# A change to a kernel

A Trainium2 kernel in raw Bass for eight cores. Each change is traced through the code before it is run; then its result is given, and at the end why.

## The inputs

From the reference program:

~~~python
D_MODEL = 1024
BATCH = 1
SEQ = 2048
DEPTH = 1
CHUNK = 64
PLE_DIM = 256
EPS = 1e-6
NEG = -1e30
MLA_HEADS = 4
MLA_NOPE = 128
MLA_ROPE = 64
MLA_V = 128
MLA_Q_RANK = 256
MLA_KV_RANK = 128
MLA_WIDTH = MLA_HEADS * MLA_V
ROPE_THETA = 10000.0
Q_BLOCK = 128
SWA_HEADS = 8
SWA_KV_HEADS = 2
SWA_GROUP = SWA_HEADS // SWA_KV_HEADS
SWA_HEAD_DIM = 64
SWA_WIDTH = SWA_HEADS * SWA_HEAD_DIM
WINDOW = 128
WINDOW_CHUNKS = WINDOW // CHUNK
MIX_WIDTH = MLA_WIDTH + SWA_WIDTH
REL_BUCKETS = 32
REL_MAX_DIST = 128
SPLIT_SIZES = (
    MLA_Q_RANK,
    MLA_KV_RANK,
    MLA_ROPE,
    MLA_WIDTH,
    SWA_WIDTH,
    SWA_KV_HEADS * SWA_HEAD_DIM,
    SWA_KV_HEADS * SWA_HEAD_DIM,
    SWA_WIDTH,
)
IN_WIDTH = sum(SPLIT_SIZES)
kernel_name = "hybrid_mla_swa_sink_chunk_causal_layer"
_drawn_inputs = setup_inputs
def setup_inputs(seed: int = 0) -> dict:
    key = jax.random.key(seed)
    ks = jax.random.split(key, 20)
    f32 = jnp.float32
    def nrm(k, shape, fan_in):
        return jax.random.normal(k, shape, f32) * (fan_in ** -0.5)
    def gain(k, shape):
        return 1.0 + 0.05 * jax.random.normal(k, shape, f32)
    return {
        "x": jax.random.normal(ks[0], (BATCH, SEQ, D_MODEL), f32),
        "p": jax.random.normal(ks[1], (DEPTH, BATCH, SEQ, PLE_DIM), f32),
        "pre_norm": gain(ks[2], (DEPTH, D_MODEL)),
        "w_in": nrm(ks[3], (DEPTH, D_MODEL, IN_WIDTH), D_MODEL),
        "mla_q_norm": gain(ks[4], (DEPTH, MLA_Q_RANK)),
        "mla_w_uq": nrm(ks[5], (DEPTH, MLA_Q_RANK, MLA_HEADS * (MLA_NOPE + MLA_ROPE)), MLA_Q_RANK),
        "mla_kv_norm": gain(ks[6], (DEPTH, MLA_KV_RANK)),
        "mla_w_ukv": nrm(ks[7], (DEPTH, MLA_KV_RANK, MLA_HEADS * (MLA_NOPE + MLA_V)), MLA_KV_RANK),
        "swa_sinks": 0.5 * jax.random.normal(ks[8], (DEPTH, SWA_HEADS), f32),
        "w_out": nrm(ks[9], (DEPTH, MIX_WIDTH, D_MODEL), MIX_WIDTH),
        "post_norm": gain(ks[10], (DEPTH, D_MODEL)),
        "ple_proj": nrm(ks[11], (DEPTH, PLE_DIM, D_MODEL), PLE_DIM),
        "ple_norm": gain(ks[12], (DEPTH, D_MODEL)),
        "ple_gate": nrm(ks[13], (DEPTH, D_MODEL, D_MODEL), D_MODEL),
        "rel_bias": 0.1 * jax.random.normal(ks[14], (REL_BUCKETS, SWA_HEADS), f32),
    }
def setup_inputs(seed=0):
    import zlib
    import numpy as np
    out = dict(_drawn_inputs(seed))
    spreads = {}
    factors = {'mla_q_norm': 3.071, 'swa_sinks': 51.526, 'ple_norm': 3.121, 'rel_bias': 3.537}
    for name, (base, spread) in spreads.items():
        noise = np.random.default_rng([zlib.crc32(name.encode()), seed]).standard_normal(out[name].shape)
        drawn = base * np.exp(spread * noise) if base else spread * noise
        out[name] = __import__('jax').numpy.asarray(drawn.astype(out[name].dtype))
    for name, factor in factors.items():
        out[name] = (out[name] * factor).astype(out[name].dtype)
    return out
~~~

## The kernel

This version passes the check below. Parts that the changes do not touch are left out, as marked.

~~~python
from contextlib import ExitStack
import numpy as np
import concourse.bass as bass
from concourse import mybir
ALU = mybir.AluOpType
ACT = mybir.ActivationFunctionType
AX = mybir.AxisListType
F32 = mybir.dt.float32
F32R = mybir.dt.float32r
CORES = 8
P = 128
D = 1024
# ... lines 13 to 19 left out
SLOTS = S // CH // CORES
# ... lines 21 to 28 left out
RANK = 128
QT = Q_RANK // P
LAT = RANK + ROPE
# ... lines 32 to 53 left out
STEPS = """
    lat 0, lat 1, lat 2, lat 3, bias, sum 0, sum 1, sum 2, sum 3, lat 4, lat 5, rstd_turn, lat 6, lat 7, lat 8, lat 9, lat 10, lat 11, lat 12,
    lat 13, cq 0, lat 14, cq 1, lat 15, cq_sum, rope 0, rope 1, nope 0, nope 1, k 0, qlat 0, qlat 1, qs 0, qs 1, qs 2,
    qs 3, gs 0, v 0, sws 0, gs 1, sws 1, v_turn, gs 2, swt 0, sws 2, gs 3, sws 3, swt 1, gm 0, swo 0, swo 1, swt 2, kt 0,
    gm 1, kt 1, kp 0, gm 2, swo 2, swt 3, kt 2, kp 1, swo 3, score 0 0 0, gm 3, kt 3, score 0 1 0, kp 2, score 1 0 0,
# ... lines 59 to 68 left out
    z 2 1 1, z 2 1 2, z 3 1 0, z 3 1 1, z 3 1 2, z 4 0 0, z 5 0 0, z 6 0 0, z 7 0 0, z 4 0 1, z 5 0 1, z 6 0 1, z 7 0 1,
    z 4 1 0, z 5 1 0, z 6 1 0, z 7 1 0, z 4 1 1, z 5 1 1, z 6 1 1, z 7 1 1, z 4 1 2, z 5 1 2, z 6 1 2, z 7 1 2,
"""
def pe_plan():
    steps = [step.split() for step in STEPS.split(",") if step.strip()]
    return [(kind, *map(int, at)) for kind, *at in steps]
def weights_of(step):
    kind = step[0]
    if kind in ("cq", "k", "v", "qs", "gs", "gm"):
        return [step]
    return {"rope": [("uq_rope", 0)], "nope": [("uq_nope", 0)], "y": [("out", *step[1:2])], "z": [("gate", *step[1:2])],
            "e": [("proj", 0), ("proj", 1)]}.get(kind, [])
PLAN = pe_plan()
W_TILES = list(dict.fromkeys(w for step in PLAN for w in weights_of(step)))
W_AT = {w: n for n, w in enumerate(W_TILES)}
LAST_USE = {w: step for step in PLAN for w in weights_of(step)}
W_SLOT = [n % W_RING for n in range(W_AT["proj", 0])] + [4, 5]
W_SLOT += [W_SPARE] + [W_SLOT[W_AT["out", k]] for k in Y_FIRST[:-1]]
W_SLOT += [W_SLOT[W_AT["out", Y_FIRST[-1]]], 6, 7] + [W_SLOT[W_AT["out", k]] for k in Y_LAST] + [4]
W_BEFORE = [max([m for m in range(n) if W_SLOT[m] == W_SLOT[n]], default=None) for n in range(len(W_TILES))]
W_TURN = [sum(W_SLOT[m] == W_SLOT[n] for m in range(n)) for n in range(len(W_TILES))]
PE_US = {"bias": 0.4, "sum": 0.25, "lat": 2.2, "rstd_turn": 0.45, "cq": 2.6, "k": 5.2, "v": 5.2, "cq_sum": 1.5, "qs": 2.6, "v_turn": 0.45,
         "rope": 1.3, "nope": 1.3, "sws": 0.9, "qlat": 0.7, "gs": 2.6, "gm": 2.6, "swt": 0.45, "swo": 0.65, "kt": 0.45,
         "kp": 0.45, "score": 1.1, "turn": 0.45, "mul": 0.65, "bc": 0.25, "uv": 0.65, "y": 0.65, "e": 1.3, "h_turn": 0.45,
         "z": 0.65}
START, LAT_US = 6.7, 2.5
AFTER = {
    "bias": [(16.0, "bias_load"), (1.5, "bias_store"), (0.5, "bias_copy")],
    "lat": [(0.2, "lat_copy"), (1.2, "lat_sum"), (2.6, "latent_square")],
    "cq": [(0, "cq_high"), (0.9, "cq_low")],
    "cq_sum": [(0.0, "q_mean"), (0.5, "q_rstd"), (2.5, "q_scale")],
    "k": [(0.0, "kw_high"), (0.9, "kw_low")],
    "v": [(0, "v_copy")],
    "v_turn": [(0.0, "vw_high"), (0.9, "vw_low")],
    "qs": [(1, "q_win_high"), (2.8, "q_win_low")],
    "rope": [(0, "q_rope"), (1.9, "rope_high"), (2.6, "rope_low")],
    "nope": [(0, "nope_high"), (1.2, "nope_low")],
    "qlat": [(0.2, "qlat_high"), (1.9, "qlat_low")],
    "gs": [(2.0, "gate_tanh"), (2.9, "gate")],
    "gm": [(0.2, "gate_tanh"), (0.2, "gate")],
    "sws": [(0, "win_scores"), (3.5, "win_exps"), (5.4, "win_inverse"), (5.7, "win_normalise")],
    "swt": [(0.2, "win_turn_high"), (0.9, "win_turn_low")],
    "swo": [(1.0, "win_gate"), (1.9, "win_high"), (2.7, "win_low")],
    "kt": [(0.0, "kt_high"), (0.6, "kt_low")],
    "kp": [(0, "kp_high"), (1.6, "kp_low")],
    "turn": [(0, "turn_high"), (0, "turn_low")],
    "bc": [(0.0, "gate_scale")],
    "uv": [(0.0, "uv_gate"), (0.7, "uv_high"), (1.4, "uv_low")],
    "h_turn": [(0, "h_high"), (0.6, "h_low")],
}
BEFORE = {
    "lat": [(9.0, "load_x"), (0.6, "x_square"), (-0.8, "x_sum"), (6.5, "x_high"), (3.5, "x_low")],
    "weights": [(11.3, "load_w"), (5.0, "w_high"), (3.6, "w_low")],
}
HIGH_ON_VECTOR = [("gate", 0)]
LOADED_EARLIER = {("out", Y_LAST[0]): 10.0}
# ... lines 125 to 131 stand in the diff
    parts, now, start, end, read, bank_read = [], START, {}, {}, {}, {}
    def add(time, kind, *at):
        parts.append((time, len(parts), (kind, *at)))
    def ready(step):
        kind, at = step[0], step[1:]
        if step == ("cq", 0):
            return end["rstd_turn",] + OWN_EVERY * (KT // 2 - 1) + OWN_PARTS[-1][0] + 1.5
        if kind == "score":
            return read["kp", at[0]]
        if kind == "turn":
            return max(read["score", at[0], r, (2 * at[1] + 1) // BT] for r in range(2))
        if kind == "bc":
            return read["score", at[0], 1, at[0]] + 1.2
        if kind == "h_turn":
            return end["y", Y_LAST[-1], at[0], at[1]] + 5.5
        if kind == "z":
            return read["h_turn", at[1], at[0] // 4]
        needs = {"swt": ("sws", *at), "swo": ("swt", *at), "mul": ("turn", *at), "qlat": ("nope", *at), "rope": ("cq", 1),
                 "v_turn": ("v", 0), "sws": ("qs", 3), "uv": ("mul", SLOTS - 1, 2 * SLOTS - 1)}
        return read[needs[kind]] if kind in needs else 0.0
    for step in PLAN:
        kind = step[0]
        item = {"mul": ("o", *step[1:2]), "y": ("y", *step[2:]), "z": ("z", *step[2:])}.get(kind, step)
        item = ("sums",) if kind == "sum" else item
        bank, first = banks.at[item][0], item not in bank_read
        now = max(now, ready(step), bank_read.get(bank, 0.0) if first else 0.0)
        start[step], end[step] = now, now + (LAT_US if kind == "lat" else PE_US[kind])
        add(now, *step)
        now = end[step]
        for late, part in AFTER.get(kind, []):
            add(now + late, part, *(step if part in ("gate_tanh", "gate") else step[1:]))
        read[step] = now + AFTER.get(kind, [(0.0,)])[-1][0] + 0.7
        if kind == "score":
            _, s, r, b = step
            add(now, "score_max", *step[1:])
            if b == s:
                for c in range(s + 1):
                    read["score", s, r, c] = now + 1.4 + 0.65 * (c + 1)
                    bank_read[banks.at["score", s, r, c][0]] = read["score", s, r, c]
                add(now + 1.2, "exps", s, r)
                if r:
                    add(now + 1.5 + 0.65 * (s + 1), "row_sums", s)
                    add(now + 1.6 + 0.65 * (s + 1), "inv_wide", s)
        if step == ("sum", SLOTS - 1):
            add(now, "own_mean")
            add(now + 0.3, "own_rstd")
            add(now + 1.6, "rstd_wide")
        if kind == "rstd_turn":
            for j in range(KT // 2):
                for late, part in OWN_PARTS:
                    add(now + OWN_EVERY * j + late, part, j)
        if kind == "mul" and step == ("mul", *key_pairs(step[1])[-1]):
            add(now, "o_high", step[1])
            add(now + 0.5, "o_low", step[1])
            read[step] = now + 1.2
        if kind == "y" and step[1] == Y_LAST[-1]:
            _, _, t, half = step
# ... lines 189 to 232 left out
    for b, late in enumerate(V_LOW):
        add(start["score", 0, 0, 0] + late, "v_low", b)
# ... lines 235 to 263 left out
def f32(ap):
    return ap.bitcast(F32)
# ... lines 266 to 268 left out
        self.uses, self.turns, self.at = [0] * len(tensors), {}, {}
# ... lines 270 to 274 left out
        self.at[item] = (bank, self.uses[bank])
# ... lines 276 to 285 left out
    def full(self, item):
        return self.full_sem(item), self.fulls[item]
# ... lines 288 to 294 left out
def layer(nc, a):
    with ExitStack() as ctx:
# ... lines 297 to 308 left out
        (x_lo, x_raw, x_hi, w_lat, q_win, kw_hi, kw_lo, vw_hi, vw_lo, _, w_end_raw, x_own, e_tok, ht_hi, ht_lo, w_end_lo,
         w_end_hi, k_hi, k_lo, v_lo, v_hi, k_rot, k_rot_lo) = overlay(
# ... lines 311 to 318 left out
            [("k_hi", [P, S], F32R), ("k_lo", [P, S], F32R), ("v_lo", [P, NT, P], F32R), ("v_hi", [P, NT, P], F32R),
# ... lines 320 to 337 left out
        _, w_spare_raw, turned, w_spare_lo, w_spare_hi, latent = overlay(
            [("last_turned", [P, 2, BANK], F32R), ("w_spare_raw", [P, D], F32)],
            [("turned", [P, 2, BANK], F32R), ("w_spare_lo", [P, D], F32R), ("w_spare_hi", [P, D], F32R)],
            [("latent", [P, NT, LAT], F32)])
# ... lines 342 to 360 left out
        inv_wide = sb("inv_wide", [P, 2, P])
# ... lines 362 to 379 left out
        banks = Banks([ctx.enter_context(nc.psum_tensor(f"bank{i}", [P, BANK], F32)) for i in range(8)],
                      [sem(f"bank_full{i}") for i in range(8)], [sem(f"bank_free{i}") for i in range(8)])
# ... lines 382 to 409 left out
        (mean_x_done, eps_c_done, mean_c_done, inv_c_done, latent_scaled, v_hi_done, v_lo_done, k_rot_step, k_rope_done,
         k_hi_done, k_rot_done, win_biased, win_max_step, win_exp_done, win_sink_done, win_inv_step, win_scaled, win_turn_hi_done,
         win_gated, win_hi_done, masked_max, max_step, sum_step, inv_wide_done, turn_hi_done, mul_done,
         ol_hi_done, uv_gated, uv_hi_done) = \
            (sem(n) for n in (
                "mean_x_done", "eps_c_done", "mean_c_done", "inv_c_done", "latent_scaled", "v_hi_done", "v_lo_done",
# ... lines 416 to 456 left out
        def win_sums(i, e):
            return banks["swo", i][e * DH:(e + 1) * DH, :].rearrange("p (h e q) -> p h e q", h=PAIRS, e=2)[:, :, e, :]
# ... lines 459 to 466 left out
        def block_of(b):
            return slice(b * BT, (b + 1) * BT)
# ... lines 469 to 483 left out
        def _(sp):
# ... lines 485 to 494 left out
            def load_w(n):
                if W_BEFORE[n] is not None:
                    sp.wait_ge(*w_used(W_BEFORE[n]))
                elif W_SLOT[n] == W_SPARE:
                    sp.wait_ge(v_lo_done, SLOTS)
# ... lines 500 to 541 left out
            sp.dma_start(ident[:, :], a["eye"]).then_inc(ident_here, 16)
            for n in range(X_SLOTS):
                load_x(SLOTS + n)
            sp.dma_start(q_gain[:, :], a["q_gain"]).then_inc(gains_here, 16)
            sp.dma_start(kv_gain[:, :], a["kv_gain"]).then_inc(gains_here, 16)
            run({"load_x": lambda n: load_x(n) if n >= X_SLOTS + SLOTS else None, "load_w": load_w, "bias_store": bias_store, "bias_load": bias_load,
                 "load_constants": load_constants, "load_row": load_row, "load_p": load_p, "load_gains": load_gains, "load_own": load_own,
                 "store": store})
            sp.wait_ge(stored, 16 * len(Z_PIECES))
        @block.gpsimd
        def _(pool):
            def power(out, src, done):
                nc.gpsimd.tensor_tensor(out, src, minus_half[:, :].to_broadcast(list(src.shape)), ALU.pow).then_inc(done, 1)
            def widen(ap, n):
                return ap.to_broadcast([P, n])
            def own_rstd():
                pool.wait_ge(*banks.free(("sums",)))
                power(rstd_s[:, :], others(mean_x_eps)[:, :, 0], rstd_s_done)
            def mask():
                pool.wait_ge(*banks.full(("lat", NT - 1)))
                pool.dma_start(k_rot_lo[ROPE:ROPE + SLOTS, :], a["mask"]).then_inc(mask_here, 16)
            def q_rstd():
                pool.wait_ge(*banks.free(("cq_sum",)))
                power(q_rms[:, :], q_mean_sq[:, :], q_rms_done)
            def block_norms(b):
                at = block_of(b)
                rest = slice(b * BT + 1, (b + 1) * BT)
                pool.wait_ge(*banks.free(("sums",)))
                pool.wait_ge(row_squared, (b + 1) * (BT - 1))
                pool.wait_ge(latent_squared, SLOTS + (b + 1) * (BT - 1))
                nc.gpsimd.tensor_tensor(mean_x_eps[:, rest], mean_x[:, rest], widen(eps[:, :], BT - 1), ALU.add).then_inc(mean_x_done, 1)
                pool.wait_ge(mean_x_done, b + 1)
                nc.gpsimd.tensor_tensor(eps_c[:, at], mean_x_eps[:, at], widen(eps[:, :], BT), ALU.mult).then_inc(eps_c_done, 1)
                power(rstd_x[:, at], mean_x_eps[:, at], k_rot_step)
                pool.wait_ge(eps_c_done, b + 1)
                nc.gpsimd.tensor_tensor(mean_c_eps[:, at], mean_c[:, at], eps_c[:, at], ALU.add).then_inc(mean_c_done, 1)
                pool.wait_ge(mean_c_done, b + 1)
                power(inv_c[:, at], mean_c_eps[:, at], inv_c_done)
            def key_rope(b):
                at = block_of(b)
                rot = latent[:, at, RANK:LAT]
                two = lambda ap: ap.rearrange("p t (a d) -> p t a d", a=2)
                cos, sin = (key_rotary[:, at, i:i + 1, :] for i in range(2))
                if b == 0:
                    pool.wait_ge(rotary_here, 32)
                pool.wait_ge(k_rot_step, 4 * b + 1)
                nc.gpsimd.tensor_tensor(k_norm[:, :, :], rot, rstd_x[:, at].rearrange("p (t b) -> p t b", b=1)
                                        .to_broadcast([P, BT, ROPE]), ALU.mult).then_inc(k_rot_step, 1)
                pool.wait_ge(k_rot_step, 4 * b + 2)
                nc.gpsimd.tensor_tensor(two(rot), two(k_norm[:, :, :]), cos.to_broadcast([P, BT, 2, HALF]), ALU.mult)\
                  .then_inc(k_rot_step, 1)
                nc.gpsimd.tensor_tensor(two(k_swap[:, :, :]), two(k_norm[:, :, :]), sin.to_broadcast([P, BT, 2, HALF]), ALU.mult)\
                  .then_inc(k_rot_step, 1)
                pool.wait_ge(k_rot_step, 4 * b + 4)
                nc.gpsimd.tensor_tensor(rot[:, :, 0:HALF], rot[:, :, 0:HALF], k_swap[:, :, HALF:ROPE], ALU.subtract)\
                  .then_inc(k_rope_done, 1)
# ... lines 598 to 603 stand in the diff
                                        .to_broadcast([P, PAIRS, P]), ALU.mult).then_inc(win_scaled, 1)
            def widen_inverse(s):
                pool.wait_ge(sum_step, 2 * s + 2)
                if s:
                    pool.wait_ge(*banks.full(("bc", s - 1)))
                nc.gpsimd.tensor_copy(inv_wide[:, :, :], row_inv[:, 2 * s:2 * s + 2].rearrange("p (r b) -> p r b", b=1)
                                      .to_broadcast([P, 2, P])).then_inc(inv_wide_done, 1)
            def token_rstd(n, squared, count, limit, done):
                one = slice(n, n + 1)
                pool.wait_ge(squared, count)
                nc.gpsimd.tensor_tensor(mean[:, one], halves[:, n, 0:1], halves[:, n, 1:2], ALU.add).then_inc(norm_step, 1)
                pool.wait_ge(norm_step, norm_count[0] + 1)
                nc.gpsimd.tensor_tensor(mean_eps[:, one], mean[:, one], limit[:, :], ALU.add).then_inc(norm_step, 1)
                pool.wait_ge(norm_step, norm_count[0] + 2)
                norm_count[0] += 2
                power(rstd[:, one], mean_eps[:, one], done)
            norm_count = [0]
            nc.gpsimd.memset(ones[:, :], 1.0).then_inc(consts_set, 1)
            pool.dma_start(onehot[:, :], a["buckets"]).then_inc(bias_tables_here, 16)
            pool.dma_start(rel[:, :], a["rel_bias"]).then_inc(bias_tables_here, 16)
            nc.gpsimd.memset(minus_half[:, :], -0.5).then_inc(consts_set, 1)
            nc.gpsimd.memset(eps[:, :], EPS).then_inc(consts_set, 1)
            nc.gpsimd.memset(eps4[:, :], 4 * EPS).then_inc(consts_set, 1)
            pool.wait_ge(consts_set, 4)
            pool.dma_start(q_rot_hi[ROPE:ROPE + SLOTS, :, :, :], a["slot_of"]).then_inc(mask_here, 16)
# ... lines 629 to 635 stand in the diff
        def _(act):
            def copy(out, src, done, scale=1.0):
                nc.scalar.activation(out, src, ACT.Copy, scale=scale).then_inc(done, 1)
            def lat_gain(k):
                if k == 0:
                    act.wait_ge(gain_here, 16)
                act.wait_ge(lat_here[k // 2], 16)
                copy(w_lat_raw[:, k, :], w_lat_raw[:, k, :], lat_gained, gain[:, k:k + 1])
            def lat_high(half):
                act.wait_ge(lat_gained, (half + 1) * KT // 2)
                copy(w_lat[:, k_half(half), 0:LAT], w_lat_raw[:, k_half(half), :], lat_hi_done)
            def x_high(n):
                i = SPLIT.index(n)
                act.wait_ge(*x_arrived(n))
                if i >= HI_SLOTS:
                    act.wait_ge(*banks.full(("lat", SPLIT[i - HI_SLOTS])))
                copy(x_hi[:, i % HI_SLOTS], x_tile(n), x_hi_done)
            def bias_copy():
                act.wait_ge(*banks.full(("bias",)))
                nc.scalar.activation(by_distance[:, :], banks["bias",][0:SWA_HEADS, 0:SPAN], ACT.Copy)\
                  .then_inc(banks.free_sem(("bias",)), 1)
            def lat_copy(n):
                act.wait_ge(*banks.full(("lat", n)))
                if n >= 2:
                    act.wait_ge(latent_squared, n - 1)
                if n in WHOLE:
                    copy(latent[:, TILES[n], :], banks["lat", n][:, 0:LAT], banks.free_sem(("lat", n)))
                else:
                    copy(lat_low[:, n % 2, :], banks["lat", n][:, LAT:2 * LAT], lat_copied)
            def latent_square(n):
                t = TILES[n]
                act.wait_ge(*banks.free(("lat", n)))
                nc.scalar.activation(lat_low[:, n % 2, 0:RANK], latent[:, t, 0:RANK], ACT.Square, scale=RANK ** -0.5,
                                     accum_out=mean_c[:, t:t + 1]).then_inc(latent_squared, 1)
            def x_square(n):
                act.wait_ge(*x_arrived(n))
                if n == 0:
                    act.wait_ge(first_here, 16)
                if n >= SQ_SLOTS:
                    act.wait_ge(x_summed, n - SQ_SLOTS + 1)
                nc.scalar.activation(x_sq[:, n % SQ_SLOTS], x_tile(n), ACT.Square, scale=D ** -0.5).then_inc(x_squared, 1)
            def rstd_rows():
                act.wait_ge(rstd_s_done, 1)
                copy(rstd_wide[:, :, :], rstd_s[:, :].rearrange("p (s b) -> p s b", b=1).to_broadcast([P, SLOTS, P]), rstd_wide_done)
            def row_square(r):
                act.wait_ge(row_here[r % ROW_SLOTS], 16 * (r // ROW_SLOTS + 1))
                row, t = rows[:, r % ROW_SLOTS, :], TILES[SLOTS + r]
                nc.scalar.activation(row, row, ACT.Square, scale=D ** -0.5, accum_out=mean_x[:, t:t + 1]).then_inc(row_squared, 1)
            def u_high(j):
                act.wait_ge(u_scaled, min(2 * j + 2, KT - 1))
                if j == KT // 2 - 1:
                    act.wait_ge(*banks.free(("rstd_turn",)))
                copy(u_hi[:, 2 * j:2 * j + 2, :], xs_raw[:, 2 * j:2 * j + 2, :], u_hi_done)
            def w_high(n):
                kind = W_TILES[n][0]
                raw, _, high = w_parts(n)
# ... lines 692 to 741 left out
            def v_high(b):
# ... lines 743 to 745 left out
                copy(v_hi[:, block_of(b), :], latent[:, block_of(b), 0:RANK], v_hi_done)
# ... lines 747 to 752 left out
            def win_turn_high(i):
                act.wait_ge(*banks.full(("swt", i)))
                if i >= 2:
                    act.wait_ge(*banks.full(("swo", i - 2)))
# ... lines 757 to 780 left out
            def turn_high(s, pair):
# ... lines 782 to 785 left out
                elif n == 2:
                    act.wait_ge(v_lo_done, 2)
                else:
                    act.wait_ge(*banks.full(("swo", SLOTS - 1)))
# ... lines 790 to 835 left out
        def _(dve):
            def low(out, src, hi, done):
                nc.vector.tensor_tensor(out, src, f32(hi), ALU.subtract).then_inc(done, 1)
            def low_scaled(out, src, scale, hi, done):
                nc.vector.scalar_tensor_tensor(out, src, scale, f32(hi), ALU.mult, ALU.subtract).then_inc(done, 1)
            def lat_low_part(half):
                dve.wait_ge(lat_hi_done, half + 1)
                low(w_lat[:, k_half(half), LAT:2 * LAT], w_lat_raw[:, k_half(half), :], w_lat[:, k_half(half), 0:LAT], lat_lo_done)
            def x_low(n):
                i = SPLIT.index(n)
                dve.wait_ge(x_hi_done, i + 1)
                low(x_lo[:, n % X_SLOTS], x_tile(n), x_hi[:, i % HI_SLOTS], x_lo_done)
# ... lines 848 to 859 left out
            def lat_sum(n):
                dve.wait_ge(lat_copied, SPLIT.index(n) + 1)
                nc.vector.tensor_tensor(latent[:, TILES[n], :], banks["lat", n][:, 0:LAT], lat_low[:, n % 2, :], ALU.add)\
# ... lines 863 to 873 left out
            def u_low(j):
                dve.wait_ge(u_hi_done, j + 1)
                at = slice(2 * j, 2 * j + 2)
                low(u_lo[:, at, :], xs_raw[:, at, :], u_hi[:, at, :], u_lo_done)
            def w_low(n):
# ... lines 879 to 891 left out
                else:
                    low(lo, raw, high, w_lo_done)
            def wkv_low():
                dve.wait_ge(wkv_hi_done, 2)
                low(wkv_lo[:, 0], wkv_raw[:, 0], wkv_hi[:, 0], wkv_lo_done)
                low_scaled(wkv_lo[:, 1], wkv_raw[:, 1], kv_gain[:, 0:1], wkv_hi[:, 1], wkv_lo_done)
            def cq_low(j):
                item = ("cq", j)
                dve.wait_ge(cq_hi_done, j + 1)
                low(cq_lo[:, j, :], banks[item][:, 0:OWN], cq_hi[:, j, :], banks.free_sem(item))
            def q_mean():
                dve.wait_ge(*banks.full(("cq_sum",)))
                nc.vector.tensor_scalar(q_mean_sq[:, :], banks["cq_sum",][:, 0:SLOTS], EPS, None, ALU.add)\
                  .then_inc(banks.free_sem(("cq_sum",)), 1)
            def q_scale():
                dve.wait_ge(q_rms_done, 1)
                nc.vector.tensor_scalar(q_factor[:, :], q_rms[:, :], MLA_SCALE, None, ALU.mult).then_inc(q_factor_done, 1)
                nc.vector.tensor_scalar(q_minus[:, :], q_rms[:, :], -MLA_SCALE, None, ALU.mult).then_inc(q_factor_done, 1)
            def kw_low(_):
                dve.wait_ge(kw_hi_done, 2 * KV)
                for v in range(KV):
                    for c in range(2):
                        half = slice(c * DH, (c + 1) * DH)
                        last = v == KV - 1 and c == 1
                        low(kw_lo[half, v, :], banks["k", 0][v * DH:(v + 1) * DH, :], kw_hi[half, v, :],
                            banks.free_sem(("k", 0)) if last else kw_lo_done)
            def vw_low():
                dve.wait_ge(vw_hi_done, 1)
                low(vw_lo[:, :, :, :, :].rearrange("p s v c d -> p (s v) c d"), both(banks["v_turn",]),
                    vw_hi[:, :, :, :, :].rearrange("p s v c d -> p (s v) c d"), banks.free_sem(("v_turn",)))
            def q_win_low(m):
                dve.wait_ge(q_win_hi_done, 2 * m + 2)
                for e in range(2):
                    low(q_win[DH:P, :, 2 * m + e, :], slots(banks["qs", m][e * DH:(e + 1) * DH, 0:OWN]),
                        q_win[0:DH, :, 2 * m + e, :], banks.free_sem(("qs", m)) if e else q_win_first_low)
            def q_rope(j):
                item = banks["rope", j]
                straight, swapped = item[:, 0:OWN], item[:, OWN:2 * OWN]
                if j == 0:
                    dve.wait_ge(rotary_here, 32)
                else:
                    dve.wait_ge(rope_step, 3 * j)
                dve.wait_ge(*banks.full(("rope", j)))
                nc.vector.tensor_tensor(q_turned[:, :], straight, own_rotary[:, 0, :], ALU.mult).then_inc(rope_step, 1)
                nc.vector.tensor_tensor(swapped, swapped, own_rotary[:, 1, :], ALU.mult).then_inc(rope_step, 1)
                dve.wait_ge(rope_step, 3 * j + 2)
                nc.vector.tensor_tensor(swapped, swapped, q_turned[:, :], ALU.add).then_inc(rope_step, 1)
            def rope_low(j):
                dve.wait_ge(rope_hi_done, 4 * j + 4)
                for e in range(2):
                    low(q_rot[ROPE:P, :, 2 * j + e, :], slots(banks["rope", j][e * ROPE:(e + 1) * ROPE, OWN:2 * OWN]),
                        q_rot[0:ROPE, :, 2 * j + e, :], banks.free_sem(("rope", j)) if e else rope_first_low)
            def nope_low(j):
                dve.wait_ge(nope_hi_done, j + 1)
                two = slice(2 * j, 2 * j + 2)
                low(qn_lo[:, two, :], pairs_of(banks["nope", j][:, :]), qn_hi[:, two, :], banks.free_sem(("nope", j)))
            def qlat_low(j):
                dve.wait_ge(qlat_hi_done, 2 * j + 2)
                for i in range(2):
                    low_scaled(ql_lo[:, :, 2 * j + i, :], slots(banks["qlat", j][:, i * OWN:(i + 1) * OWN]), kv_gain[:, 0:1],
                               ql_hi[:, :, 2 * j + i, :], banks.free_sem(("qlat", j)) if i else qlat_first_low)
            def gate(*item):
                dve.wait_ge(gate_tanh_done, GATES.index(item) + 1)
                at = item[1] + (HEADS if item[0] == "gs" else 0)
                nc.vector.scalar_tensor_tensor(gates[:, at, :], gates[:, at, :], 1.0, banks[item][:, 0:OWN],
                                               ALU.add, ALU.mult).then_inc(banks.free_sem(item), 1)
            def latent_scale(b):
                at = block_of(b)
                dve.wait_ge(inv_c_done, b + 1)
# ... lines 961 to 972 stand in the diff
                    dve.wait_ge(bias_here, 32)
                    dve.wait_ge(sink_here, 32)
                    nc.vector.tensor_scalar(sink_minus[:, :], sink[:, :], -1.0, None, ALU.mult).then_inc(sink_turned, 1)
                    dve.wait_ge(sink_turned, 1)
                if i >= 2:
                    dve.wait_ge(*banks.full(("swt", i - 2)))
                dve.wait_ge(*banks.full(item))
                nc.vector.scalar_tensor_tensor(win[:, i % 2], banks[item][:, :].rearrange("p (h k) -> p h k", h=PAIRS),
                                               SWA_SCALE, bias[:, :, :], ALU.mult, ALU.add).then_inc(banks.free_sem(item), 1)
                dve.wait_ge(*banks.free(item))
                if i == 0:
                    nc.vector.tensor_tensor(win[:, i % 2], win[:, i % 2], lead[:, :].rearrange("p (b k) -> p b k", b=1)
                                            .to_broadcast([P, PAIRS, P]), ALU.add).then_inc(win_biased, 1)
                    dve.wait_ge(win_biased, 1)
                nc.vector.tensor_reduce(win_key_max[:, i, :], win[:, i % 2], AX.X, ALU.max).then_inc(win_max_step, 1)
                dve.wait_ge(win_max_step, 3 * i + 1)
                nc.vector.scalar_tensor_tensor(win_minus[:, i, :], win_key_max[:, i, :], -1.0, sink_minus[:, :], ALU.mult, ALU.min)\
                  .then_inc(win_max_step, 1)
                dve.wait_ge(win_max_step, 3 * i + 2)
                nc.vector.tensor_tensor(win_sink[:, i, :], sink[:, :], win_minus[:, i, :], ALU.add).then_inc(win_max_step, 1)
            def win_inverse(i):
                dve.wait_ge(win_exp_done, PAIRS * (i + 1))
                dve.wait_ge(win_sink_done, i + 1)
                nc.vector.tensor_tensor(win_sum[:, i, :], win_key_sum[:, i, :], win_sink_exp[:, i, :], ALU.add)\
                  .then_inc(win_inv_step, 1)
                dve.wait_ge(win_inv_step, 2 * i + 1)
                nc.vector.reciprocal(win_inv[:, i, :], win_sum[:, i, :]).then_inc(win_inv_step, 1)
            def win_turn_low(i):
                item = ("swt", i)
                dve.wait_ge(win_turn_hi_done, i + 1)
                low(wt_lo[:, i % 2, :], banks[item][:, :], wt_hi[:, i % 2, :], banks.free_sem(item))
            def win_gate(i):
                dve.wait_ge(*banks.full(("swo", i)))
                dve.wait_ge(*banks.free(("gs", 3)))
                for e in range(2):
                    half = slice(e * DH, (e + 1) * DH)
                    nc.vector.tensor_tensor(win_sums(i, e), win_sums(i, e), gates[half, HEADS:2 * HEADS, i * CH:(i + 1) * CH],
                                            ALU.mult).then_inc(win_gated, 1)
            def win_low(i):
                dve.wait_ge(win_hi_done, 2 * i + 2)
                for e in range(2):
                    part = (slice(e * DH, (e + 1) * DH), slice(HEADS, 2 * HEADS), slice(i * CH, (i + 1) * CH))
                    low(mix_lo[part], win_sums(i, e), mix_hi[part], banks.free_sem(("swo", i)) if e else win_first_low)
            def kt_low(b):
                at = slice(b * BLK, (b + 1) * BLK)
                dve.wait_ge(k_hi_done, b + 1)
                low(k_lo[:, at], banks["kt", b][:, :], k_hi[:, at], banks.free_sem(("kt", b)))
            def kp_low(b):
                at = slice(b * BLK, (b + 1) * BLK)
                dve.wait_ge(k_rot_done, 2 * b + 2)
                low(k_rot_lo[0:ROPE, at], banks["kp", b][0:ROPE, :], k_rot[0:ROPE, at], banks.free_sem(("kp", b)))
            def score_max(s, r, b):
                step, n = ("score", s, r, b), 2 * s + r
                dve.wait_ge(*banks.full(step))
                nc.vector.tensor_reduce(chunk_max[:, n, b:b + 1], banks[step][:, :], AX.X, ALU.max).then_inc(masked_max, 1)
                dve.wait_ge(masked_max, SCORES.index(step) + 1)
# ... lines 1029 to 1050 left out
            def turn_low(s, pair):
# ... lines 1052 to 1054 left out
                low(lo, banks[step][:, :], hi, banks.free_sem(step))
            def gate_scale(s):
                if s == 0:
                    for m in range(HEADS):
                        dve.wait_ge(*banks.free(("gm", m)))
                dve.wait_ge(*banks.full(("bc", s)))
                part = gates[:, 0:HEADS, s * CH:(s + 1) * CH]
                nc.vector.tensor_tensor(part, part, heads(banks["bc", s][:, 0:OWN]), ALU.mult).then_inc(banks.free_sem(("bc", s)), 1)
            def o_low(s):
                dve.wait_ge(ol_hi_done, s + 1)
                low(ol_lo[:, :, s, :], heads(banks["o", s][:, 0:OWN]), ol_hi[:, :, s, :], banks.free_sem(("o", s)))
            def uv_gate(j):
                dve.wait_ge(*banks.full(("uv", j)))
                for s in range(SLOTS):
                    dve.wait_ge(*banks.free(("bc", s)))
                nc.vector.tensor_tensor(pairs_of(banks["uv", j][:, :]), pairs_of(banks["uv", j][:, :]),
                                        gates[:, 2 * j:2 * j + 2, :], ALU.mult).then_inc(uv_gated, 1)
            def uv_low(j):
                dve.wait_ge(uv_hi_done, j + 1)
                low(mix_lo[:, 2 * j:2 * j + 2, :], pairs_of(banks["uv", j][:, :]), mix_hi[:, 2 * j:2 * j + 2, :],
                    banks.free_sem(("uv", j)))
            def p_low():
                dve.wait_ge(p_hi_done, 1)
                low(p_lo[:, :, :], p_raw[:, :, :], p_hi[:, :, :], p_lo_done)
            def make_h(t, half):
                if t == 0 and half == 0:
                    dve.wait_ge(last_here, 48)
                dve.wait_ge(y_rstd_done, t + 1)
                y = banks["y", t, half][:, :]
                nc.vector.scalar_tensor_tensor(y, y, rstd[:, t:t + 1], post_gain[:, cols(half)], ALU.mult, ALU.mult)\
                  .then_inc(y_scaled, 1)
                dve.wait_ge(y_scaled, 2 * t + half + 1)
                nc.vector.tensor_tensor(h_tok[:, t, cols(half)], y, x_own[:, t, cols(half)], ALU.add)\
                  .then_inc(banks.free_sem(("y", t, half)), 1)
            def make_e(t):
                if t == 0:
                    dve.wait_ge(last_here, 48)
                dve.wait_ge(e_rstd_done, t + 1)
                for half in range(2):
                    item = ("e", t, half)
                    nc.vector.scalar_tensor_tensor(e_tok[:, t, cols(half)], banks[item][:, :], rstd[:, 2 + t:3 + t],
                                                   ple_gain[:, cols(half)], ALU.mult, ALU.mult).then_inc(banks.free_sem(item), 1)
            def h_low(t, half):
                item = ("h_turn", t, half)
                part = (slice(None), slice(4 * half, 4 * half + 4), tokens_of(t))
                dve.wait_ge(h_hi_done, 2 * t + half + 1)
                low(ht_lo[part], banks[item][:, :].rearrange("p (k t) -> p k t", k=4), ht_hi[part], banks.free_sem(item))
            def z_out(t, piece):
                n, at = Z_PIECES.index((t, piece)), piece_cols(t, piece)
                out = out_tok[:, t, at]
                dve.wait_ge(z_tanh_done, n + 1)
                dve.wait_ge(*banks.free(("e", t, at.start // BANK)))
                nc.vector.scalar_tensor_tensor(out, out, 1.0, e_tok[:, t, at], ALU.add, ALU.mult).then_inc(gated, 1)
                dve.wait_ge(gated, n + 1)
                nc.vector.tensor_tensor(out, out, h_tok[:, t, at], ALU.add).then_inc(out_done, 1)
            run({"lat_low": lat_low_part, "x_sum": lambda n: sum_x(n) if n < SLOTS else None, "own_mean": own_mean,
                 "x_low": lambda n: x_low(n) if n in SPLIT else None, "lat_sum": lambda n: lat_sum(n) if n in SPLIT else None,
# ... lines 1112 to 1118 stand in the diff
                 "make_e": make_e, "h_low": h_low, "z_out": z_out})
        @block.tensor
        def _(pe):
            def begin(item):
                if banks.reused(item):
                    pe.wait_ge(*banks.before(item))
            def products(out, triples, first=True, last=True):
                for i, (w_h, w_l, v_h, v_l) in enumerate(triples):
                    nc.tensor.matmul(out, w_h, v_h, start=(first and i == 0), stop=False)
                    nc.tensor.matmul(out, w_h, v_l, start=False, stop=False)
                    ins = nc.tensor.matmul(out, w_l, v_h, start=False, stop=(last and i == len(triples) - 1))
                return ins
            def weights(w):
                n = W_AT[w]
                pe.wait_ge(w_lo_done, w_count(n + 1))
                return w_parts(n)[2], w_parts(n)[1]
            def bias_by_distance():
                pe.wait_ge(bias_tables_here, 32)
                nc.tensor.matmul(banks["bias",][0:SWA_HEADS, 0:SPAN], rel[:, :], onehot[:, :], start=True, stop=True)\
                    .then_inc(banks.full_sem(("bias",)), 1)
            def lat_whole(n):
                begin(("lat", n))
                if n == 0:
                    pe.wait_ge(first_here, 16)
                for k in range(KT):
                    if n == 0:
                        pe.wait_ge(lat_gained, k + 1)
                    if n or k == KT // 2:
                        pe.wait_ge(*x_arrived(n))
                    ins = nc.tensor.matmul(banks["lat", n][:, 0:LAT], x_tile(n)[:, k, :], w_lat_raw[:, k, :], start=(k == 0),
                                           stop=(k == KT - 1))
                ins.then_inc(banks.full_sem(("lat", n)), 1)
            def lat(n):
                i, at, out = SPLIT.index(n) % HI_SLOTS, n % X_SLOTS, banks["lat", n]
                begin(("lat", n))
                pe.wait_ge(x_lo_done, SPLIT.index(n) + 1)
                for k in range(KT):
                    if n == SPLIT[0] and k % (KT // 2) == 0:
                        pe.wait_ge(lat_lo_done, k // (KT // 2) + 1)
                    steps = [(x_hi[:, i, k, :], 2 * LAT), (x_lo[:, at, k, :], LAT)]
                    for x, width in steps if k == 0 else steps[::-1]:
                        ins = nc.tensor.matmul(out[:, 0:width], x, w_lat[:, k, 0:width], start=(k == 0 and width > LAT),
                                               stop=(k == KT - 1 and width > LAT))
                ins.then_inc(banks.full_sem(("lat", n)), 1)
            def sum_row(n):
                if n == 0:
                    begin(("sums",))
                    pe.wait_ge(consts_set, 1)
                pe.wait_ge(x_summed, n + 1)
                nc.tensor.matmul(banks["sums",][:, n:n + 1], x_sum[:, n, :], ones[:, 0:1], start=True, stop=True)\
                    .then_inc(sum_read, 1)
            def project(*item):
                kind, m = item
                w_h, w_l = (w.rearrange("p (k c) -> p k c", k=KT) for w in weights(item))
                begin(item)
                out = banks[item][:, :] if kind in "kv" else slots(banks[item][:, 0:OWN])
# ... lines 1175 to 1240 left out
            def win_out(i):
                item = ("swo", i)
# ... lines 1243 to 1250 left out
            def key_turn(b):
                pe.wait_ge(latent_scaled, b + 1)
                turn_all(("kt", b), [(latent[:, b * BT + i, 0:RANK], P) for i in range(BT)])
            def rotary_turn(b):
                pe.wait_ge(k_rope_done, 2 * b + 2)
                turn_all(("kp", b), [(latent[:, b * BT + i, RANK:LAT], ROPE) for i in range(BT)])
# ... lines 1257 to 1282 left out
            def mul(s, n):
                last = n == 2 * (s + 1) - 1
                if n == 0:
                    begin(("o", s))
                    pe.wait_ge(v_lo_done, s + 1)
                pe.wait_ge(*banks.free(("turn", s, n)))
                out = banks["o", s][:, 0:OWN]
                for i in range(2):
                    kt, at = 2 * n + i, slice(i * OWN, (i + 1) * OWN)
                    hi, lo = turned_parts(turn_at[s, n])
                    ins = products(out, [(v_hi[:, kt, :], v_lo[:, kt, :], hi[:, at], lo[:, at])],
                                   n == 0 and i == 0, last and i == 1)
                ins.then_inc(mul_done, 1)
            def inverse_turn(s):
                pe.wait_ge(inv_wide_done, s + 1)
                turn_all(("bc", s), [(inv_wide[:, r, :], P) for r in range(2)])
# ... lines 1299 to 1319 left out
            def y(k, t, half):
                if k in Y_FIRST:
                    pe.wait_ge(*banks.free(("swo", SLOTS - 1)))
# ... lines 1323 to 1332 left out
            def z(k, t, piece):
                pe.wait_ge(*banks.free(("h_turn", t, k // 4)))
                tokens(("z", k, t, piece), ("z", t, piece), ("gate", k), (ht_hi, ht_lo), k, k == 0, k == KT - 1,
# ... lines 1336 to 1340 left out
            run({**projections, "bias": bias_by_distance, "lat": lambda n: lat_whole(n) if n in WHOLE else lat(n), "rstd_turn": rstd_turn,
                 "sum": sum_row, "cq_sum": query_squares,
                 "v_turn": v_turn, "rope": lambda j: up("rope", j), "nope": lambda j: up("nope", j), "qlat": query_latents,
                 "sws": win_score, "swt": win_turn, "swo": win_out, "kt": key_turn, "kp": rotary_turn, "score": score,
# ... lines 1345 to 1383 left out
def layouts(pre_norm, w_in, mla_q_norm, mla_w_uq, mla_kv_norm, mla_w_ukv, swa_sinks, w_out, post_norm,
# ... lines 1385 to 1389 left out
    ukv = mla_w_ukv[0].reshape(RANK, HEADS, 2 * P)
    other = {
        "uq_rope": [np.stack([rope, swapped], 2).transpose(1, 0, 2, 3, 4).reshape(P, D)],
        "uq_nope": [uq[:, :, :, :NOPE].transpose(1, 0, 2, 3).reshape(P, D)],
        "out": w_out[0].reshape(KT, P, D), "proj": ple_proj[0].reshape(2, P, D), "gate": ple_gate[0].reshape(KT, P, D),
# ... lines 1395 to 1397 left out
    return {
        "gain": pre_norm[0].reshape(KT, P).T, "w_lat": tiled(w_in[:, Z["lat"]:Z["lat"] + LAT]).reshape(P, KT, LAT),
        "q_gain": mla_q_norm[0].reshape(QT, P).T, "kv_gain": mla_kv_norm[0].reshape(RANK, 1),
# ... lines 1401 to 1432 left out
~~~

## The check

Each version is built for the chip and then run in the instruction-level simulator with its race detector on. The run must end, and the outputs must be finite and agree with the reference within bounds. A version can fail by a data race, a semaphore race, a deadlock, NaN or inf, wrong values, a read of memory that it has not written, or a refusal by the build. The simulator fills memory that was never written with NaN and refuses most reads of bytes that still belong to an earlier tile. The race detector takes semaphore waits and drains, with what follows from them, as order. Queue order serves between TensorE's matmuls and transposes, except in the row-tile case below; on another engine it does not order a compute instruction's write after an earlier compute instruction's read, whatever the distance. It also counts as data races, when nothing orders them, two engines on one PSUM bank and 32-partition quadrant, reads included; two matmuls from different row tiles of one tiling mode into one bank and quadrant; and two Pool instructions in which different Q7 cores both read or both write the same 16 partitions, the cores being counted from each operand's start partition. A wait on an engine's compute instruction covers its earlier compute instructions. Most reads of SBUF or PSUM bytes last written under another tensor's name are refused, padding included.

## Change 1, to the kernel above

~~~diff
--- before.py
+++ after.py
@@ -125,7 +125,7 @@
 EARLIER = {("out", Y_LAST[0]): 2.0, "proj": 3.0, "k": 0.0, "uq_nope": 2, "gate": 2, "gm": -1, "out": -1, "qs": 3, "cq": 1, "v": 0.5}
 ROW_FIRST, ROW_EVERY = 53.0, 3.9
 KEYS = [(2.0, "block_norms"), (8.5, "latent_scale"), (8.7, "key_rope"), (11.6, "v_high")]
-V_LOW = [3.5, 1.5, 22, 34.5]
+V_LOW = [0.5, 1.5, 22, 34.5]
 OWN_EVERY = 3.5
 OWN_PARTS = [(0.0, "u_scale"), (2.0, "u_high"), (4.2, "u_low")]
 def agenda(banks):
@@ -598,6 +598,12 @@
                 nc.gpsimd.tensor_tensor(rot[:, :, HALF:ROPE], rot[:, :, HALF:ROPE], k_swap[:, :, 0:HALF], ALU.add)\
                   .then_inc(k_rope_done, 1)
                 pool.wait_ge(k_rope_done, 2 * b + 2)
+            def v_low(b):
+                at = block_of(b)
+                pool.wait_ge(v_hi_done, b + 1)
+                pool.wait_ge(*banks.full(("swo", SLOTS - 1)))
+                nc.gpsimd.tensor_tensor(v_lo[:, at, :], latent[:, at, 0:RANK], f32(v_hi[:, at, :]), ALU.subtract)\
+                  .then_inc(v_lo_done, 1)
             def win_normalise(i):
                 pool.wait_ge(win_inv_step, 2 * i + 2)
                 nc.gpsimd.tensor_tensor(win[:, i % 2], win[:, i % 2], win_inv[:, i, :].rearrange("p (h b) -> p h b", b=1)
@@ -629,7 +635,7 @@
             pool.dma_start(sink[:, :], a["sinks"]).then_inc(sink_here, 16)
             pool.dma_start(lead[:, :], a["lead"]).then_inc(sink_here, 16)
             run({"own_rstd": own_rstd, "mask": mask, "q_rstd": q_rstd, "block_norms": block_norms,
-                 "key_rope": key_rope, "win_normalise": win_normalise, "inv_wide": widen_inverse,
+                 "key_rope": key_rope, "v_low": v_low, "win_normalise": win_normalise, "inv_wide": widen_inverse,
                  "y_rstd": lambda t: token_rstd(t, y_squared, 2 * t + 2, eps, y_rstd_done),
                  "e_rstd": lambda t: token_rstd(2 + t, e_squared, 2 * t + 2, eps4, e_rstd_done)})
         @block.scalar
@@ -961,12 +967,6 @@
                 nc.vector.tensor_tensor(latent[:, at, 0:RANK], latent[:, at, 0:RANK], inv_c[:, at]
                                         .rearrange("p (t b) -> p t b", b=1).to_broadcast([P, BT, RANK]), ALU.mult)\
                   .then_inc(latent_scaled, 1)
-            def v_low(b):
-                at = block_of(b)
-                dve.wait_ge(v_hi_done, b + 1)
-                if b == 0:
-                    dve.wait_ge(*banks.full(("swo", SLOTS - 1)))
-                low(v_lo[:, at, :], latent[:, at, 0:RANK], v_hi[:, at, :], v_lo_done)
             def win_scores(i):
                 item = ("sws", i)
                 if i == 0:
@@ -1112,7 +1112,7 @@
                  "u_scale": u_scale, "u_low": u_low, "w_low": w_low, "wkv_low": wkv_low,
                  "cq_low": cq_low, "q_mean": q_mean, "q_scale": q_scale, "kw_low": kw_low, "vw_low": vw_low,
                  "q_win_low": q_win_low, "q_rope": q_rope, "rope_low": rope_low, "nope_low": nope_low, "qlat_low": qlat_low,
-                 "gate": gate, "latent_scale": latent_scale, "v_low": v_low, "win_scores": win_scores,
+                 "gate": gate, "latent_scale": latent_scale, "win_scores": win_scores,
                  "win_inverse": win_inverse, "win_turn_low": win_turn_low, "win_gate": win_gate, "win_low": win_low,
                  "kt_low": kt_low, "kp_low": kp_low, "score_max": score_max, "row_sums": row_sums, "turn_low": turn_low,
                  "gate_scale": gate_scale, "o_low": o_low, "uv_gate": uv_gate, "uv_low": uv_low, "p_low": p_low, "make_h": make_h,
~~~

### Trace

1. The hunks, in the diff's order:
   - `V_LOW`: the first offset goes from 3.5 to 0.5, so only the agenda place of `v_low 0` moves.
   - Pool gains `v_low(b)`. It reads `latent[:, at, 0:RANK]` and `v_hi`, writes `v_lo`, waits on `v_hi_done` and the `swo 3` full semaphore, and increments `v_lo_done`.
   - Pool's `run` table gains the kind.
   - The Vector `v_low` is removed, and with it its waits.
   - Vector's `run` table loses the kind.

2. Operands. All three are SBUF tensors starting at partition 0, shape [128, 4, 128], and no PSUM is named. The Trainium skill's GPSIMD page allows an elementwise two-input op and forbids PSUM. The body subtracts `f32(v_hi...)` from `latent` into float32r `v_lo`, the same arithmetic as `low`. The skill does not say anything against a float32r output from Pool. Both inputs are fp32, so the low part should have the same value.

3. Who writes the inputs? `latent_scale(b)` on Vector increments `latent_scaled`; `v_high(b)` on Scalar copies from `latent` and increments `v_hi_done`. Some lines of `v_high` are left out. Pool waits `v_hi_done >= b+1`: 1, 2, 3, 4 for b = 0..3. The same wait stood on Vector, but there Vector itself had produced `latent`. Does Pool get that order? The copy into `v_hi` needs the scaled latent from another engine, so the hidden lines of `v_high` carry the wait on `latent_scaled` if that read is ordered at all; through Scalar it reaches Pool. The Pool neighbour `key_rope` writes only columns RANK:LAT, bytes that `v_low` does not read.

4. Who used `v_lo`'s bytes before? They are overlaid with the early tensors. Pool now waits `banks.full(("swo", SLOTS - 1))` for every b. That is a TensorE completion; `swo 3` follows `win_turn_low(3)` on Vector and `win_turn_high(3)` on Scalar, whose earlier instructions are thereby covered. The former guard was the same wait at b == 0, so it is not weakened.

5. Could Pool deadlock? `v_low(0)` needs `swo 3`, which comes on TensorE after `kp 0`, `kp 1` and `kt 2`, and needs `win_normalise(3)`; these want Pool's `key_rope(0)`, `key_rope(1)` and `block_norms(0..2)` first. The agenda is estimated from the printed numbers, ignoring bank waits:
   - `lat 15` ends at about 53.75, `nope 1` at 60.45, `k 0` at 65.65, `qs 3` at 77.45, `v 0` at 85.25.
   - `sws 3` ends at about 97.55, so `win_normalise(3)` stands at 103.25.
   - `swt 3` ends at about 110.0; `swo 3` starts at 111.6 and ends at 112.25. `score 0 0 0` starts there.
   - `v_low` is then at about 112.75, 113.75, 134.25 and 146.75.

6. The base time of `KEYS` is in left-out lines. With rows from 53.0 every 3.9 and three rows a block, block 1 is finished near 72.5 to 76.4, and its `key_rope` near 81 to 85; even block 3's is near 105 to 109. `win_normalise(3)` at 103.25 also precedes 112.75. The necessary Pool work precedes `v_low(0)`, with a margin of over 25 for `key_rope(1)`. No cycle appears there.

7. Later Pool neighbours. `score 0 1 0` ends at about 117.5, so `inv_wide 0` is at 119.75, behind `v_low(1)`. `widen_inverse(1)` waits for `bc 0`. A cycle would need `bc 0` to sit on TensorE behind a `mul 2` that waits `v_lo_done >= 3`, while `inv_wide 1` sits before `v_low(2)`. The position of `bc` is left out, but its readiness is `score 0 1 0`, far earlier than slot 2's products. Nothing printed makes the cycle.

8. Consumers. `mul(s, 0)` waits `v_lo_done, s + 1`; the products of slot s use tiles up to 4s+3, that is blocks 0..s. Pool issues b = 0, 1, 2, 3 in rising times, and a wait on a Pool compute instruction covers Pool's earlier compute instructions. `v_lo_done` has one producing engine, so no mixed increments arise.

9. Reuse of `latent` is the risky side: `v_lo_done` used to imply Vector's earlier work too. By bytes: `latent` is 16*192*4 = 12288 bytes, a block 3072. `turned` covers 0–4096 (tiles 0 to 5.3), `w_spare_raw` 4096–8192 (tiles 5.3 to 10.7), `w_spare_hi` 8192–12288.
   - `turn_high` at n == 2 waits `v_lo_done, 2`. TensorE's readers of tiles 0–5 are `kt 0`, `kt 1`, `kp 0`, `kp 1`, all before `swo 3` on TensorE, which Pool waited for. Closed.
   - `load_w` for `W_SPARE` waits `v_lo_done, SLOTS`. It overwrites tiles 8–10, which `kp 2` reads, and `kp 2` comes after `swo 3`. Does anything still order that read?

10. Formerly Vector's `kp_low(2)`, before `v_low(3)`, carried it. For `v_lo_done` to carry it now, Pool's own history must show it. `kp 2` ends at about 117.95 and `kp_low(2)` stands at 119.55; `row_sums 0` stands at 117.5 + 1.5 + 0.65 = 119.65, just behind it on Vector. `widen_inverse(0)` waits `sum_step >= 2` and is placed at 119.75, ahead of `v_low(3)` at 146.75. `widen_inverse(1)`, if before 146.75 as the score times suggest, adds `sum_step >= 4` and `bc 0`, later on both engines. So `v_lo_done = 4` still follows the read by `kp 2`.

11. `w_spare_hi` reaches tiles 11–15, read by `kp 3`. Its writer is Scalar, after the DMA, and Scalar's own `kp_high(3)` waits for that bank; the low half on Vector is likewise behind `kp_low(3)`. Pool's last read is covered by `v_lo_done = 4`. This closes by the agenda's evident order.

12. Pool core overlap: `v_low` and its neighbours cover all 128 partitions from partition 0, so each Q7 core keeps its own 16. Removing Vector's instruction takes only waits it needed itself; later Vector work has its own.

13. Forecast: a pass is likely. The riskiest access is the spare-weight load over `latent` tiles 8–10; its `v_lo_done` wait follows `kp 2` through `pool.wait_ge(sum_step, 2 * s + 2)` in `widen_inverse` ahead of `v_low(3)`. The remaining risk is a race there, or a hang if hidden agenda lines place Pool work differently.

Verdict before the run: it passes the check (chance of passing: 77 in 100).

### Result

The version passed the check. It also gave the right result on a Trainium2 chip.

## Why change 1 passed

A near version read memory that it had not written, or went out of bounds:

~~~text
RuntimeError: Attempt to read data for sbuf tensor vw_hi (id: 13) accessed memory that's potentially conflicting with
  - v_lo (line 307, 
~~~

From that version to this one:

~~~diff
--- before.py
+++ after.py
@@ -126,5 +126,5 @@
 ROW_FIRST, ROW_EVERY = 53.0, 3.9
 KEYS = [(2.0, "block_norms"), (8.5, "latent_scale"), (8.7, "key_rope"), (11.6, "v_high")]
-V_LOW = [3.5, 1.5, 22, 34.5]
+V_LOW = [0.5, 1.5, 22, 34.5]
 OWN_EVERY = 3.5
 OWN_PARTS = [(0.0, "u_scale"), (2.0, "u_high"), (4.2, "u_low")]
@@ -602,6 +602,5 @@
                 at = block_of(b)
                 pool.wait_ge(v_hi_done, b + 1)
-                if b == 0:
-                    pool.wait_ge(*banks.full(("swo", SLOTS - 1)))
+                pool.wait_ge(*banks.full(("swo", SLOTS - 1)))
                 nc.gpsimd.tensor_tensor(v_lo[:, at, :], latent[:, at, 0:RANK], f32(v_hi[:, at, :]), ALU.subtract)\
                   .then_inc(v_lo_done, 1)
~~~

`v_lo` shares an overlay with early tensors, `vw_hi` among them. `agenda` gives parts a time, and with `V_LOW = [3.5, 1.5, 22, 34.5]` the part `v_low 1` stands ahead of `v_low 0`. In the near version only b == 0 waited for `banks.full(("swo", SLOTS - 1))`, so on Pool block 1 could be written first, unguarded. The message names `vw_hi` being read where `v_lo` had taken the bytes. The reader is not named; likely it is a `win_out` matmul, whose lines are left out.

Two lines now prevent this. `pool.wait_ge(*banks.full(("swo", SLOTS - 1)))` stands before every subtraction, and 0.5 puts block 0 first. The second also makes `v_lo_done` match `pe.wait_ge(v_lo_done, s + 1)`: count 1 now means block 0, where the old order on Pool would have counted block 1 first.

The passing Vector kernel had the old order and the b == 0 wait too. There earlier Vector work gave the cover: `win_gate(3)` (end of `swo 3` + 1.0) waits for `swo 3` full, and `score_max` (+1.1) for a later matmul; both precede +1.5. Pool runs neither.

The deciding rules, that most reads of bytes last written under another tensor's name are refused and that a wait on an engine's compute instruction covers its earlier compute instructions, come from the check's description.

The trace in hindsight. The forecast was right. Step 4 decided it, with the wait placed before every block; step 8 supplied the rising order. Two details, at least, are false, and neither decides the result. Step 4 calls the b == 0 wait the former guard, but block 1 was issued before that wait. Step 11 gives `w_spare_hi` tiles 11–15 and `kp 3` as their reader: byte 8192 falls inside tile 10, and tiles 10 and 11 belong to block 2, which `kp 2` reads. What is missing: step 1 saw `v_low 0` move, but no step noted that 3.5 had put block 1 first, nor that Vector's `win_gate(3)` and `score_max` used to cover it. The last step named the spare-weight load as riskiest, while the near run broke at `vw_hi`. Steps 3, 6, 7, 10 and 11 rest partly on left-out lines: `v_high`, the base time of `KEYS`, the place of `bc`, the body of `row_sums`, `kp_high`. The recounted times agree: `swo 3` ends at 112.25, and `v_low` stands at 112.75, 113.75, 134.25 and 146.75. The pass settles the deadlock, `latent` and float32r doubts for this build.

To carry over. When a guarded write moves to another engine, sort its parts by issue time and check that the first one issued carries the wait, since the old engine's neighbouring waits do not move with it. Check too that a counted semaphore still names the blocks its readers expect.
